# A change to a kernel

A Trainium2 kernel in Tile for eight cores. Each change is traced through the code before it is run; then its result is given, and at the end why.

## The inputs

From the reference program:

~~~python
D_MODEL = 2048
BATCH = 1
SEQ = 512
DEPTH = 1
HEAD_DIM = 128
N_HEADS_A = 8
N_HEADS_B = 8
D_A = N_HEADS_A * HEAD_DIM
D_B = N_HEADS_B * HEAD_DIM
D_MIX = D_A + D_B
Q_RANK = 512
IDX_HEADS = 16
IDX_DIM = 64
TOPK_MAX = 256
N_BUCKETS = 32
MAX_DISTANCE = 128
Q_BLOCK = 128
N_GROUPS = 4
EXPERTS_PER_GROUP = 8
N_EXPERTS = N_GROUPS * EXPERTS_PER_GROUP
EXPERT_TOPK = 2
D_EXPERT = 512
MOE_BLOCK = 128
N_MOD = 6
EPS = 1e-6
IN_COLS = (Q_RANK, HEAD_DIM, HEAD_DIM, IDX_DIM, IDX_HEADS, D_B, D_B, D_B)
D_IN = sum(IN_COLS)
kernel_name = "hymba_dsa_stickbreak_hmoe_layer"
_drawn_inputs = setup_float32
def setup_float32(seed: int = 0) -> dict:
    key = jax.random.key(0)
    ks = jax.random.split(key, 24)
    f = jnp.float32
    nrm = lambda k, shape, s: jax.random.normal(k, shape, f) * s
    L, D = DEPTH, D_MODEL
    return {
        "x": nrm(ks[0], (BATCH, SEQ, D), 1.0),
        "c": nrm(ks[1], (BATCH, D), 1.0),
        "w_mod": nrm(ks[2], (L, D, N_MOD * D), 0.5 * D ** -0.5),
        "b_mod": nrm(ks[3], (L, N_MOD * D), 0.02),
        "ln1_g": 1.0 + nrm(ks[4], (L, D), 0.02),
        "w_in": nrm(ks[5], (L, D, D_IN), D ** -0.5),
        "q_norm_g": 1.0 + nrm(ks[6], (L, Q_RANK), 0.02),
        "w_q_up": nrm(ks[7], (L, Q_RANK, D_A + IDX_HEADS * IDX_DIM), Q_RANK ** -0.5),
        "q_gain": 1.0 + nrm(ks[8], (L, HEAD_DIM), 0.02),
        "k_gain": 1.0 + nrm(ks[9], (L, HEAD_DIM), 0.02),
        "rel_bias": nrm(ks[10], (N_BUCKETS, N_HEADS_A), 0.5),
        "gn_a": 1.0 + nrm(ks[11], (L, D_A), 0.02),
        "gn_b": 1.0 + nrm(ks[12], (L, D_B), 0.02),
        "w_out": nrm(ks[13], (L, D_MIX, D), D_MIX ** -0.5),
        "ln2_g": 1.0 + nrm(ks[14], (L, D), 0.02),
        "router_g": nrm(ks[15], (L, D, N_GROUPS), D ** -0.5),
        "router_e": nrm(ks[16], (L, D, N_EXPERTS), D ** -0.5),
        "w_gate": nrm(ks[17], (L, N_EXPERTS, D, D_EXPERT), D ** -0.5),
        "w_up": nrm(ks[18], (L, N_EXPERTS, D, D_EXPERT), D ** -0.5),
        "w_down": nrm(ks[19], (L, N_EXPERTS, D_EXPERT, D), D_EXPERT ** -0.5),
    }
def setup_float32(seed=0):
    import zlib
    import numpy as np
    out = dict(_drawn_inputs(seed))
    spreads = {}
    factors = {'ln1_g': 4.006,
     'q_norm_g': 4.74,
     'q_gain': 8.0,
     'k_gain': 8.0,
     'gn_a': 8.0,
     'gn_b': 7.873,
     'ln2_g': 4.507}
    for name, (base, spread) in spreads.items():
        noise = np.random.default_rng([zlib.crc32(name.encode()), seed]).standard_normal(out[name].shape)
        drawn = base * np.exp(spread * noise) if base else spread * noise
        out[name] = __import__('jax').numpy.asarray(drawn.astype(out[name].dtype))
    for name, factor in factors.items():
        out[name] = (out[name] * factor).astype(out[name].dtype)
    return out
def setup_inputs():
    return {k: jnp.asarray(v).astype(jnp.bfloat16) for k, v in setup_float32(0).items()}
~~~

## The kernel

This version passes the check below. Parts that the changes do not touch are left out, as marked.

~~~python
import math
from contextlib import ExitStack
import numpy as np
import ml_dtypes
import concourse.bass as bass
from concourse import mybir
F32 = mybir.dt.float32
BF16 = mybir.dt.bfloat16
AF = mybir.ActivationFunctionType
ALU = mybir.AluOpType
AX = mybir.AxisListType
ALL = ("core_a", "core_b", "hbm")
GROUPS = [list(range(8))]
P = 128
NEG = -1.0e30
CAP = 64
EPS = 1e-6
LNEXP = "natural_log_exp_and_others"
def input_shard_spec():
    return {
        "w_gate": (None, ALL, None, None),
        "w_up": (None, ALL, None, None),
        "w_down": (None, ALL, None, None),
    }
def _bucket(dist):
    d = np.maximum(dist, 1).astype(np.float32)
    v = np.log(d / np.float32(16)).astype(np.float32) / np.float32(math.log(8.0))
    large = 16 + (v * np.float32(16)).astype(np.int32)
    large = np.minimum(large, 31)
    return np.where(dist < 16, dist, large)
# ... lines 31 to 62 left out
def kernel(tc, ins, outs):
    nc = tc.nc
    out = outs[0]
    V, A, G, T = nc.vector, nc.scalar, nc.gpsimd, nc.tensor
# ... lines 67 to 71 left out
    f2_d = nc.dram_tensor("bias_rows", [8, 576], BF16)
    ET = mybir.EngineType
    es = ExitStack()
    with es:
        big = es.enter_context(tc.sbuf_pool(name="big", bufs=6))
        exp_ = es.enter_context(tc.sbuf_pool(name="ex", bufs=2))
        cst = es.enter_context(tc.sbuf_pool(name="cst", bufs=1))
# ... lines 79 to 83 left out
        def bigt(name, shape, dt=BF16):
            return big.tile(shape, dt, name=name, tag="big")
        def ext(name, shape, dt=BF16):
            return exp_.tile(shape, dt, name=name, tag="ex")
        def ps(name="ps"):
            return psum.tile([P, 512], F32, name=name, tag="ps")
        def psb(name="psb"):
            return psum.tile([P, 1024], BF16, name=name, tag="ps")
        def w2(name):
            return wk.tile([P, 512], F32, name=name, tag="w2", bufs=4)
        def b1(name):
            return wk.tile([P, 512], BF16, name=name, tag="b1", bufs=7)
        def k2(name, shape, dt=BF16):
            return wk.tile(shape, dt, name=name, tag="k2", bufs=9)
        def sub(hi_of, hi, lo):
            return V.tensor_tensor(lo, hi_of, hi, op=ALU.subtract)
        def after(dma, gate):
            tc.add_manual_dep(dma.ins, gate.ins.name, mybir.DependencyInfo(mybir.DependencyClass.Sync, mybir.DependencyReason.DATA), reason="pace the loads")
        def weave(*gens):
            gens = list(gens)
            while gens:
                for g in list(gens):
                    if next(g, "end") == "end":
                        gens.remove(g)
        A.preload_act_table_set(LNEXP)
        def small(name, ap, shape):
            t = cst.tile(shape, BF16, name=name)
            nc.sync.dma_start(out=t[:], in_=ap)
            return t
# ... lines 113 to 120 left out
        bmod = cst.tile([P, 6, 2], BF16, name="bmod")
        ln1 = cst.tile([P, 8, 2], BF16, name="ln1")
# ... lines 123 to 125 left out
        rel = cst.tile([33, 8], BF16, name="rel")
        V.memset(rel[:], 1.0)
        nc.sync.dma_start(out=rel[0:32, :], in_=ins["rel_bias"][:, :])
        oh = wk.tile([33, 1024], BF16, name="oh", tag="k2", bufs=9)
# ... lines 130 to 142 left out
        cfs = cst.tile([P, 3 * P + 64], F32, name="cfs")
        nc.sync.dma_start(out=cfs[:], in_=cf_d[:, :])
        I32, SWAP, ONES = (cfs[:, j * P:(j + 1) * P] for j in range(3))
        PAIR = cbs[:, 9 * P + CAP:9 * P + CAP + 64]
        FOLD = cfs[:, 3 * P:3 * P + 64]
        cm = {n: cbs[:, j * P:(j + 1) * P] for j, n in enumerate(B16)}
        I16, ONES16 = cm["ident"], cm["ones"]
        IOTA = cbs[:, 9 * P:9 * P + CAP]
# ... lines 151 to 159 left out
        def load_wq(c0):
            return [nc.sync.dma_start(out=wq[r * 16:(r + 1) * 16, :, c0:c0 + 1024], in_=ins["w_q_up"][0][r * 64:(r + 1) * 64, c0:c0 + 1024].rearrange("(j p) c -> p j c", p=16))
                    for r in range(8)]
# ... lines 163 to 165 left out
        qd = wk.tile([P, 2, 8, P], BF16, name="qd")
        G.memset(qd[:], 0.0)
        epsb = cst.tile([P, 1], F32, name="epsb")
        V.memset(epsb[:], EPS)
        oneb = cst.tile([P, 1], F32, name="oneb")
        V.memset(oneb[:], 1.0)
        gvec = cst.tile([P, 1], F32, name="gvec")
        V.memset(gvec[:], 1.0)
        def rstd_act(ssq, n, dst):
            A.activation(dst, ssq, AF.Ln, bias=epsb[:dst.shape[0], 0:1], scale=1.0 / n)
            return A.activation(dst, dst, AF.Exp, scale=-0.5)
        cs = cst.tile([P, 16], F32, name="cs")
        cu = cst.tile([P, 16], F32, name="cu")
# ... lines 179 to 183 left out
        c2 = cst.tile([P, 16, 2], BF16, name="c2")
        V.tensor_copy(c2[:, :, 0], cu[:])
        sub(cu[:], c2[:, :, 0], c2[:, :, 1])
        def matvec(w, dst, bsl):
            pm = ps("pm")
            for v in range(2):
                for m in range(2):
                    for k in range(16):
                        i = (v * 2 + m) * 2
                        T.matmul(pm[:, i:i + 2], w[:, k, v, m::2], c2[:, k, :], start=(k == 0), stop=(k == 15))
            V.tensor_reduce(dst.rearrange("p v m -> p (v m)"), pm[:, 0:8].rearrange("p (i t) -> p i t", t=2), axis=AX.X, op=ALU.add)
            V.tensor_tensor(dst, dst, bsl, op=ALU.add)
        xT = ext("xT", [P, 16, 512])
        def x_tr(i):
            for hf in range(2):
                pt = psb("pxt")
                for k8 in range(8):
                    k = hf * 8 + k8
                    r, m = k // 2, k % 2
                    T.transpose(pt[:, k8 * P:(k8 + 1) * P], xr[:, i, r * 256 + m:(r + 1) * 256:2], I16)
                (V.tensor_copy if hf else A.copy)(xT[:, hf * 8:hf * 8 + 8, i * P:(i + 1) * P], pt[:].rearrange("p (k t) -> p k t", k=8))
        mo = cst.tile([P, 5], F32, name="mo")
# ... lines 206 to 208 left out
        modA = cst.tile([P, 8, 5], F32, name="modA")
        with tc.collective(replica_groups=GROUPS, shared_outs=[modA[:]], sems=1) as cc:
            inc = cc.remote_dma_broadcast_einops(modA[:], mo[:], remote_sem=cc.sems[0], repeat="R p f -> S p R f")
            cc.wait_inc(cc.sems[0], inc, acquire=[modA[:]])
        x_tr(0)
        F = wk.tile([8, 1024], BF16, name="F", tag="k2", bufs=9)
# ... lines 215 to 219 left out
        A1 = cst.tile([P, 8, 2], F32, name="A1")
        V.scalar_tensor_tensor(A1[:], modA[:, :, 2:4], 1.0, ln1[:], op0=ALU.add, op1=ALU.mult)
        A1f = A1[:].rearrange("p r m -> p (r m)")
        sh = cst.tile([P, 16, 2], BF16, name="sh")
# ... lines 224 to 231 left out
        R1 = k2("R1", [P, 512], F32)
        pr = ps("pr")
        sc = 128.0 ** -0.5
        pbq = ps("pbq")
        bqk = cst.tile([P, 3], F32, name="bqk")
        ppj = [None] * 3
        gates = {}
        def qb_bias(j):
            for k in range(16):
                T.matmul(pbq[:, 2 * j:2 * j + 2], wraw[:, k, 106 + j * P:106 + (j + 1) * P], sh[:, k, :], start=(k == 0), stop=(k == 15))
        def qb_scale(j, ks):
            c_ = slice(106 + j * P, 106 + (j + 1) * P)
            for k in ks:
                A.activation(whi[:, k, j * P:(j + 1) * P], wraw[:, k, c_], AF.Copy, scale=A1f[:, k:k + 1])
            for k in ks:
                V.scalar_tensor_tensor(wraw[:, k, c_], wraw[:, k, c_], A1f[:, k:k + 1], whi[:, k, j * P:(j + 1) * P], op0=ALU.mult, op1=ALU.subtract)
        def qb_lo(j, k0):
            c_ = slice(106 + j * P, 106 + (j + 1) * P)
            ks = slice(k0, k0 + 4)
            pv_ = k2("vlo", [P, 4, P], F32)
            G.tensor_tensor(out=pv_[:], in0=wraw[:, ks, c_], in1=A1f[:, ks].unsqueeze(2).to_broadcast([P, 4, P]), op=ALU.mult)
            G.tensor_tensor(out=wraw[:, ks, c_], in0=pv_[:], in1=whi[:, ks, j * P:(j + 1) * P], op=ALU.subtract)
        def qb_hi(j, ks):
            for k in ks:
                A.activation(whi[:, k, j * P:(j + 1) * P], wraw[:, k, 106 + j * P:106 + (j + 1) * P], AF.Copy, scale=A1f[:, k:k + 1])
                if k % 4 == 3:
                    qb_lo(j, k - 3)
        def qb_mm(j, ks):
            if ppj[j] is None:
                ppj[j] = ps(f"pp{j}")
            nl = 2
            for k in ks:
                for l in range(nl):
                    w_ = whi[:, k, j * P:(j + 1) * P] if l == 0 else wraw[:, k, 106 + j * P:106 + (j + 1) * P]
                    g_ = T.matmul(ppj[j][:], w_, xT[:, k, :], start=(k == 0 and l == 0), stop=(k == 15 and l == nl - 1))
            return g_
        hl = []
        def evac(j):
            t = w2(f"ev{j}")
            if j == 0:
                V.scalar_tensor_tensor(t[:], ppj[j][:], sc, R1[:], op0=ALU.mult, op1=ALU.mult)
            else:
                V.tensor_tensor(t[:], ppj[j][:], R1[:], op=ALU.mult)
            h_, l_ = b1(f"h{j}"), b1(f"l{j}")
            A.activation(h_[:], t[:], AF.Identity, bias=bqk[:, j:j + 1])
            V.scalar_tensor_tensor(l_[:], t[:], bqk[:, j:j + 1], h_[:], op0=ALU.add, op1=ALU.subtract)
            hl.append((h_, l_))
        NS = 106
        wsh = wk.tile([P, 16, NS], BF16, name="wsh", tag="wsh")
# ... lines 281 to 283 left out
        for l in range(2):
            T.matmul(pr[:], ONES16, ddb[:, l, :], start=(l == 0), stop=(l == 1))
        pps = ps("pps")
        def sh_scale(ks):
            for k in ks:
                A.activation(wsh[:, k, :], wraw[:, k, 0:NS], AF.Copy, scale=A1f[:, k:k + 1])
                V.scalar_tensor_tensor(wraw[:, k, 0:NS], wraw[:, k, 0:NS], A1f[:, k:k + 1], wsh[:, k, :], op0=ALU.mult, op1=ALU.subtract)
        def sh_mm(i, ks):
            ts = slice(i * P, (i + 1) * P)
            for k in ks:
                T.matmul(pps[0:NS, ts], wsh[:, k, :], xT[:, k, ts], start=(k == 0), stop=False)
                T.matmul(pps[0:NS, ts], wraw[:, k, 0:NS], xT[:, k, ts], start=False, stop=(k == 15))
        bsh = cst.tile([P, 2], F32, name="bsh")
        sh_scale(range(8))
        sh_mm(0, range(8))
        x_tr(1)
        sh_scale(range(8, 16))
        sh_mm(0, range(8, 16))
        x_tr(2)
        sh_mm(1, range(16))
        x_tr(3)
        V.tensor_reduce(bsh[0:NS, 0:1], pbs[0:NS, 0:2], axis=AX.X, op=ALU.add)
        V.tensor_copy(gvec[0:64, :], gq[:])
        V.tensor_tensor(bsh[0:NS, 1:2], bsh[0:NS, 0:1], gvec[0:NS, :], op=ALU.mult)
        rstd_act(pr[:], 2048.0, R1[:])
        sh_mm(2, range(16))
        qb_bias(0)
        sh_mm(3, range(16))
        for h in range(8):
            src = bass.AP(f2_d[:, :].tensor, h * 576, [[1, 64], [1, 512]])
            nc.gpsimd.dma_start(out=biasT[(h % 2) * 64:(h % 2) * 64 + 64, h // 2, :], in_=src)
        qb_scale(0, range(6))
        shr = k2("shr", [P, 512], F32)
        shs = k2("shs", [P, 2, 512])
        tsh = w2("tsh")
        V.tensor_tensor(tsh[0:NS, :], pps[0:NS, :], R1[0:NS, :], op=ALU.mult)
        A.activation(shs[0:NS, 0, :], tsh[0:NS, :], AF.Identity, scale=gvec[0:NS, 0:1], bias=bsh[0:NS, 1:2])
        V.tensor_scalar(shr[0:NS, :], tsh[0:NS, :], bsh[0:NS, 0:1], None, op0=ALU.add)
        V.scalar_tensor_tensor(shs[0:NS, 1, :], shr[0:NS, :], gvec[0:NS, 0:1], shs[0:NS, 0, :], op0=ALU.mult, op1=ALU.subtract)
        sqc = b1("sqc")
        A.activation(sqc[0:64, :], shr[0:64, :], AF.Square)
        qb_mm(0, range(4))
        psc = ps("psc")
        T.matmul(psc[0:1, :], ONES16[0:64, 0:1], sqc[0:64, :], start=True, stop=True)
        sqr1 = k2("sqr1", [1, 512], F32)
        A.copy(sqr1[:], psc[0:1, :])
        cq = wk.tile([P, 4, 2, 64], BF16, name="cq")
        ki = k2("ki", [P, 2, 512])
        wi = wk.tile([16, 64], F32, name="wi")
        ka = k2("ka", [P, 512], F32)
        va = k2("va", [P, 2, 512])
        sc8 = wk.tile([8, 64], F32, name="sc8")
        with tc.collective(replica_groups=GROUPS, shared_outs=[cq[:], ki[:], wi[:], ka[:], va[:], sc8[:]], sems=2) as cc:
# ... lines 337 to 347 left out
            inc1 += cc.remote_dma_broadcast_einops(sc8[:], sqr1[:].rearrange("p (s t) -> p s t", s=8), remote_sem=s1, rearrange="R p S t -> S (R p) t")
            cc.wait_inc(s0, inc, acquire=[cq[:], ki[:], wi[:]])
            cc.wait_inc(s1, inc1, acquire=[ka[:], va[:], sc8[:]])
        with nc.allow_non_contiguous_dma(reason="small vectors"):
            qgn = small("qgn", ins["q_gain"][0].rearrange("(p o) -> p o", o=1), [P, 1])
# ... lines 353 to 356 left out
            rout = cst.tile([P, 2, 36], BF16, name="rout")
# ... lines 358 to 362 left out
        def load_expert(pool_tile, i, gate=None):
            e, which = order[i]
            name = ("w_gate", "w_up", "w_down")[which]
            shape = [P, 16, 512] if which < 2 else [P, 4, 2048]
            t = pool_tile(f"ew{e}{which}", shape)
            for q in range(4):
                if which < 2:
                    src = ins[name][0, e].rearrange("(r p m) c -> p r (m c)", r=8, m=2)[:, 2 * q:2 * q + 2]
                    dst = t[:].rearrange("p (r m) c -> p r (m c)", m=2)[:, 2 * q:2 * q + 2]
                else:
                    cs_ = slice(q * 512, q * 512 + 512)
                    src = ins[name][0, e].rearrange("(p k) c -> p k c", k=4)[:, :, cs_]
                    dst = t[:, :, cs_]
                d = nc.sync.dma_start(out=dst, in_=src)
                if gate is not None:
                    after(d, gate)
                if len(pieces) >= 3:
                    after(d, pieces[-3])
                pieces.append(d)
            ew[e, which] = t
        qb_scale(0, range(6, 16))
        qb_mm(0, range(4, 10))
        gates["e1"] = qb_mm(0, range(10, 14))
        qb_bias(1)
        V.tensor_reduce(bqk[:, 0:2], pbq[:, 0:4].rearrange("p (j t) -> p j t", t=2), axis=AX.X, op=ALU.add)
        V.tensor_scalar(bqk[:, 0:1], bqk[:, 0:1], sc, None, op0=ALU.mult)
        def qup(half, q4):
            pq = ps("pq")
            for c4 in range(4):
                c0 = half * 1024 + (q4 * 4 + c4) * P
                for l in range(2):
                    for j in range(4):
                        gates["qup"] = T.matmul(pq[:, c4 * 64:(c4 + 1) * 64], wq[:, j, c0:c0 + P], cq[:, j, l, :], start=(j == 0 and l == 0), stop=(j == 3 and l == 1))
            return pq
        for q4 in range(2):
            pq = qup(1, q4)
            for par in range(2):
                hp = slice(par * 64, par * 64 + 64)
                c_ = slice(q4 * 4, q4 * 4 + 4)
                pv_ = pq[hp, 0:256].rearrange("p (c t) -> p c t", c=4)
                A.copy(qd[hp, 0, c_, hp], pv_)
                sub(pv_, qd[hp, 0, c_, hp], qd[hp, 1, c_, hp])
        for m in range(2):
# ... lines 406 to 411 left out
        wo = wk.tile([P, 16, 256], BF16, name="wo")
        nc.sync.dma_start(out=wo[:], in_=ins["w_out"][0].rearrange("(k p) c -> p k c", p=P)[:, :, own])
        load_expert(bigt, 0)
        load_expert(bigt, 1)
        pw = ps("pw")
        for par in range(2):
            T.matmul(pw[par * 64:par * 64 + 64, 0:8], wi[:], I32[0:16, par:16:2], start=True, stop=True)
        wsc = wk.tile([P, 8], F32, name="wsc")
        V.tensor_copy(wsc[:], pw[:, 0:8])
        acc2 = None
        for ct in range(8):
            px = ps("px")
            for n_, (ql_, kl_) in enumerate(((0, 0), (0, 1), (1, 0))):
                T.matmul(px[:], qd[:, ql_, ct, :], ki[:, kl_, :], start=(n_ == 0), stop=(n_ == 2))
            rl = w2("rl")
            A.activation(rl[:], px[:], AF.Relu)
            if ct == 3:
                sqk = w2("sqk")
                A.activation(sqk[:], ka[:], AF.Square)
            qb_hi(1, [ct])
            nacc = k2("acc2", [P, 512], F32)
            if ct == 0:
                V.tensor_scalar(nacc[:], rl[:], wsc[:, 0:1], None, op0=ALU.mult)
            else:
                V.scalar_tensor_tensor(nacc[:], rl[:], wsc[:, ct:ct + 1], acc2[:], op0=ALU.mult, op1=ALU.add)
            acc2 = nacc
        pcm = ps("pcm")
        for a in range(2):
            T.matmul(pcm[a * 64:a * 64 + 64, 0:256], cm["flip"][0:64, 0:64], biasT[0:64, 0, a * 256:a * 256 + 256], start=True, stop=True)
        cmask = wk.tile([P, 256], F32, name="cmask")
        V.tensor_scalar(cmask[:], pcm[:, 0:256], -1.0e29, NEG, op0=ALU.is_lt, op1=ALU.mult)
        pac = ps("pac")
        for a in range(2):
            T.matmul(pac[a * 64:a * 64 + 64, 0:256], FOLD, acc2[:, a * 256:a * 256 + 256], start=True, stop=True)
        acc = wk.tile([P, 256], F32, name="acc")
        V.tensor_tensor(acc[:], pac[:, 0:256], cmask[:], op=ALU.add)
        work = wk.tile([P, 256], F32, name="work")
        top = wk.tile([P, 128], F32, name="top")
        nmh = wk.tile([P, 256], BF16, name="nmh")
        thr = cst.tile([P, 1], F32, name="thr")
        g2s = cst.tile([P, 1], F32, name="g2s")
        epq = wk.tile([P, 64], F32, name="epq")
        qan = k2("qan", [P, 2, 512])
        kan = k2("kan", [P, 2, 512])
        vaT = k2("vaT", [P, 2, 4, P])
        modB = cst.tile([P, 4, 2], F32, name="modB")
        A2 = cst.tile([P, 2], F32, name="A2")
        s2 = cst.tile([P, 2, 2], BF16, name="s2")
        e3 = cst.tile([P, 38], F32, name="e3")
        xTo = k2("xTo", [P, 2, 512])
        gb32 = cst.tile([P, 1], F32, name="gb32")
        def mod_b(j):
            matvec(wmB[j], modB[:, 2 * j:2 * j + 2, :], bmod[:, 2 + 2 * j:4 + 2 * j, :])
        def topk(r):
            cur = acc if r == 0 else work
            V.max(top[:, r * 8:(r + 1) * 8], cur[:])
            if r < 15:
                V.match_replace(work[:], top[:, r * 8:(r + 1) * 8], cur[:], -3.0e38)
        pnq, pqs, rdq = {}, {}, {}
        def q_sq(q4):
            sq_ = w2("sqq")
            A.activation(sq_[:, 0:256], pqs[q4][:, 0:256], AF.Square)
            pnq[q4] = ps("pnq")
            T.matmul(pnq[q4][:, 0:256], ONES, sq_[:, 0:256], start=True, stop=True)
        def q_rd(q4):
            rd = rdq[q4] = w2("rdq")
            V.scalar_tensor_tensor(rd[:, 0:256].rearrange("p (h t) -> p h t", h=4), pnq[q4][:, 0:256].rearrange("p (h t) -> p h t", h=4), 1.0 / 128.0,
                                   epq[:].unsqueeze(1).to_broadcast([P, 4, 64]), op0=ALU.mult, op1=ALU.add)
            A.activation(rd[:, 0:256], rd[:, 0:256], AF.Ln)
            A.activation(rd[:, 0:256], rd[:, 0:256], AF.Exp, scale=-0.5)
        def q_fin(q4):
            rd, qs_ = rdq[q4], slice(q4 * 256, q4 * 256 + 256)
            V.scalar_tensor_tensor(rd[:, 0:256], pqs[q4][:, 0:256], g2s[:, 0:1], rd[:, 0:256], op0=ALU.mult, op1=ALU.mult)
            A.copy(qan[:, 0, qs_], rd[:, 0:256])
            G.tensor_tensor(out=qan[:, 1, qs_], in0=rd[:, 0:256], in1=qan[:, 0, qs_], op=ALU.subtract)
        topk(0)
        V.tensor_scalar(g2s[:], qgn[:], sc, None, op0=ALU.mult)
        V.tensor_tensor(g2s[:], g2s[:], kgn[:], op=ALU.mult)
        pe8 = ps("pe8")
        T.matmul(pe8[:, 0:64], ONES[0:8, :], sc8[:], start=True, stop=True)
        pnk = ps("pnk")
        T.matmul(pnk[:], ONES, sqk[:], start=True, stop=True)
        V.tensor_scalar(epq[:], pe8[:, 0:64], EPS / 512.0, EPS * EPS, op0=ALU.mult, op1=ALU.add)
        topk(1)
        pqs[0] = qup(0, 0)
        pqs[1] = qup(0, 1)
        rdk = w2("rdk")
        rstd_act(pnk[:], 128.0, rdk[:])
        G.tensor_tensor(out=rdk[:], in0=ka[:], in1=rdk[:], op=ALU.mult)
        q_sq(0)
        q_sq(1)
        topk(2)
        qb_hi(1, range(8, 12))
        topk(3)
        topk(4)
        qb_mm(0, range(14, 16))
        q_rd(0)
        A.copy(kan[:, 0, :], rdk[:])
        G.tensor_tensor(out=kan[:, 1, :], in0=rdk[:], in1=kan[:, 0, :], op=ALU.subtract)
        topk(5)
        q_rd(1)
        topk(6)
        qb_hi(1, range(12, 16))
        qb_mm(1, range(16))
        q_fin(0)
        topk(7)
        q_fin(1)
        topk(8)
        V.tensor_reduce(bqk[:, 0:2], pbq[:, 0:4].rearrange("p (j t) -> p j t", t=2), axis=AX.X, op=ALU.add)
        V.tensor_scalar(bqk[:, 0:1], bqk[:, 0:1], sc, None, op0=ALU.mult)
        topk(9)
        pva = psb("pva")
        for l in range(2):
            for i in range(4):
                T.transpose(pva[:, (l * 4 + i) * P:(l * 4 + i + 1) * P], va[:, l, i * P:(i + 1) * P], I16)
        qb_bias(2)
        V.tensor_copy(gb32[:], gnb[:])
        topk(10)
        qb_hi(2, range(8))
        A.copy(vaT[:].rearrange("p l i d -> p (l i d)"), pva[:])
        topk(11)
        qb_hi(2, range(8, 16))
        topk(12)
        V.tensor_reduce(bqk[:, 2:3], pbq[:, 4:6].rearrange("p (j t) -> p j t", t=2), axis=AX.X, op=ALU.add)
        for r in range(13, 16):
            topk(r)
        V.tensor_copy(xTo[:], xT[:, bass.ds(pid * 2, 2), :])
        qb_mm(2, range(4))
        vbT = k2("vbT", [P, 2, 4, P])
        obs = k2("obs", [P, 2, 512])
        sqbr = k2("sqbr", [1, 512], F32)
        spx = wk.tile([P, 2, 1280], BF16, name="spx", tag="wsh")
        oas = k2("oas", [P, 2, 2, 4, 64])
        rab = k2("rab", [P, 8, 64], F32)
        rao = wk.tile([P, 64], F32, name="rao")
        sb8 = k2("sb8", [8, 512], F32)
        sph, spl, al, zz = {}, {}, {}, {}
        off = {3: 0, 2: 128, 1: 384, 0: 768}
        def zmm(i):
            (qh, ql), (kh, kl) = hl[0], hl[1]
            z = zz[i] = ps(f"z{i}")
            ks = slice(i * P, (i + 1) * P)
            for n_, (l, r) in enumerate(((kh, qh), (kh, ql), (kl, qh))):
                if n_ == 2:
                    T.matmul(z[:, i * P:(i + 1) * P], I16, cm["nmask"], start=False, stop=False, skip_group_check=True)
                T.matmul(z[:, i * P:512], l[:, ks], r[:, i * P:512], start=(n_ == 0), stop=(n_ == 2))
        def soft_plus(i):
            n = 512 - 128 * i
            az = w2("az")
            A.activation(az[:, 0:n], zz[i][:, i * P:512], AF.Abs)
            A.activation(az[:, 0:n], az[:, 0:n], AF.Exp, scale=-1.0)
            A.activation(az[:, 0:n], az[:, 0:n], AF.Ln, bias=oneb[:, 0:1])
            V.scalar_tensor_tensor(az[:, 0:n], zz[i][:, i * P:512], 0.0, az[:, 0:n], op0=ALU.max, op1=ALU.add)
            sph[i], spl[i] = (spx[:, l, off[i]:off[i] + n] for l in range(2))
            V.tensor_copy(sph[i], az[:, 0:n])
            sub(az[:, 0:n], sph[i], spl[i])
        def fin_(i):
            n = 512 - 128 * i
            z = zz[i]
            for j in range(3, i - 1, -1):
                for q_, s_ in enumerate((sph[j], spl[j])):
                    T.matmul(z[:, j * P:512], cm["ntri"] if j == i else cm["nones"], s_, start=False,
                             stop=(j == i and q_ == 1), skip_group_check=True)
            al[i] = wk.tile([P, 2, n], BF16, name=f"al{i}")
            af = w2("af")
            A.activation(af[:, 0:n], z[:, i * P:512], AF.Exp)
            A.copy(al[i][:, 0, :], af[:, 0:n])
            sub(af[:, 0:n], al[i][:, 0, :], al[i][:, 1, :])
        st_ = {}
        def s1(j):
            pl = ps("pl")
            js = slice(j * P, (j + 1) * P)
            T.matmul(pl[:], qan[:, 0, js], kan[:, 0, :], start=True, stop=False)
            T.matmul(pl[:], qan[:, 0, js], kan[:, 1, :], start=False, stop=False)
            T.matmul(pl[:], qan[:, 1, js], kan[:, 0, :], start=False, stop=False)
            T.matmul(pl[:], cm["flip"], biasT[:, j, :], start=False, stop=False)
            st_[j] = pl
        def s1m(j):
            pl = st_[j]
            for a in range(2):
                T.matmul(pl[:, a * 256:a * 256 + 256], cm[f"sel{a}"], nmh[:], start=False, stop=(a == 1))
        def sm2(j):
            pl = st_[j]
            mx = wk.tile([P, 1], F32, name="mx", tag="mx", bufs=4)
            sm = wk.tile([P, 1], F32, name="sm", tag="sm", bufs=4)
            V.tensor_reduce(mx[:], pl[:], axis=AX.X, op=ALU.max, negate=True)
            pe = b1("pe")
            A.activation(pe[:], pl[:], AF.Exp, bias=mx[:, 0:1], accum_out=sm[:, 0:1])
            st_[j] = [pe, sm]
        def s3(j):
            pe, sm = st_[j]
            V.reciprocal(sm[:], sm[:])
            dg = wk.tile([P, P], BF16, name="dg", tag="dg", bufs=2)
            V.tensor_scalar(dg[:], I16, sm[:, 0:1], None, op0=ALU.mult)
            ptt = ps("ptt")
            for i in range(4):
                T.matmul(ptt[:, i * P:(i + 1) * P], pe[:, i * P:(i + 1) * P], dg[:], start=True, stop=True)
            pT = b1("pT")
            (V.tensor_copy if j % 2 else A.copy)(pT[:], ptt[:])
            st_[j] = pT
        def s4(j):
            pT = st_[j]
            poa = ps("poa")
            for i in range(4):
                for l in range(2):
                    T.matmul(poa[:, 0:P], vaT[:, l, i, :], pT[:, i * P:(i + 1) * P], start=(i == 0 and l == 0), stop=(i == 3 and l == 1))
            og_ = wk.tile([P, 2, 64], F32, name="og_", tag="og_", bufs=2)
            V.tensor_tensor(og_[:], poa[:, 0:P].rearrange("p (h t) -> p h t", h=2), gna[:, 2 * j:2 * j + 2].unsqueeze(2).to_broadcast([P, 2, 64]), op=ALU.mult)
            g_, h0 = j // 2, (j % 2) * 2
            A.copy(oas[:, g_, 0, h0:h0 + 2, :], og_[:])
            sub(og_[:], oas[:, g_, 0, h0:h0 + 2, :], oas[:, g_, 1, h0:h0 + 2, :])
            sqo = wk.tile([P, P], F32, name="sqo", tag="sqo", bufs=3)
            A.activation(sqo[:], poa[:, 0:P], AF.Square)
            st_[j] = sqo
        psa_ = []
        def s5(j):
            if not psa_:
                psa_.append(ps("psa"))
            for s_ in range(2):
                T.matmul(psa_[0][:, 0:64], ONES, st_[j][:, s_ * 64:s_ * 64 + 64], start=(j == 0 and s_ == 0), stop=(j == 3 and s_ == 1))
        s1(0)
        s1(1)
        psw = ps("psw")
        T.matmul(psw[:, 0:128], SWAP, top[:], start=True, stop=True)
        mrg = wk.tile([P, 130], F32, name="mrg")
        V.tensor_tensor(mrg[:, 0:127], top[:, 0:127], psw[:, 126::-1], op=ALU.min)
        V.tensor_copy(mrg[:, 127:128], top[:, 127:128])
        V.tensor_copy(mrg[:, 128:129], psw[:, 127:128])
        V.tensor_reduce(thr[:], mrg[:, 0:129], axis=AX.X, op=ALU.max)
        V.tensor_scalar(nmh[:], acc[:], thr[:, 0:1], NEG, op0=ALU.is_lt, op1=ALU.mult)
        es3.close()
# ... lines 643 to 657 left out
        sm2(3)
        zmm(0)
        s4(1)
        soft_plus(0)
        s3(2)
        zmm(1)
        s5(0)
        s4(2)
        s5(1)
        soft_plus(1)
        s3(3)
        qb_mm(2, range(4, 16))
        s4(3)
        s5(2)
        s5(3)
        rstd_act(psa_[0][:, 0:64], 1024.0, rao[:])
        evac(2)
        zmm(2)
        zmm(3)
        mod_b(0)
        mod_b(1)
        pv = psb("pv")
        for l, v_ in enumerate(hl[2]):
            for i in range(4):
                T.transpose(pv[:, (l * 4 + i) * P:(l * 4 + i + 1) * P], v_[:, i * P:(i + 1) * P], I16)
        soft_plus(2)
        A.copy(vbT[:].rearrange("p l i d -> p (l i d)"), pv[:])
        soft_plus(3)
        fin_(3)
        V.scalar_tensor_tensor(A2[:], modB[:, 2, :], 1.0, ln2[:], op0=ALU.add, op1=ALU.mult)
        V.tensor_copy(s2[:, :, 0], modB[:, 1, :])
        sub(modB[:, 1, :], s2[:, :, 0], s2[:, :, 1])
        V.tensor_copy(e3[:, 0:2], modB[:, 1, :])
        prb = ps("prb")
        for m in range(2):
            for l in range(2):
                T.matmul(prb[:, 0:36], s2[:, m, l:l + 1].to_broadcast([P, P]), rout[:, m, :], start=(m == 0 and l == 0), stop=(m == 1 and l == 1))
        V.tensor_copy(e3[:, 2:38], prb[:, 0:36])
        fin_(2)
        fin_(1)
        fin_(0)
        pob = ps("pob")
        for i in range(4):
            for n_, (l, la) in enumerate(((0, 0), (0, 1), (1, 0))):
                T.matmul(pob[:, i * P:512], vbT[:, l, i, :], al[i][:, la, :], start=(i == 0 and n_ == 0), stop=(i == 3 and n_ == 2))
        A.activation(obs[:, 0, :], pob[:], AF.Copy, scale=gb32[:, 0:1])
        V.scalar_tensor_tensor(obs[:, 1, :], pob[:], gb32[:, 0:1], obs[:, 0, :], op0=ALU.mult, op1=ALU.subtract)
        sqb = b1("sqb")
        A.activation(sqb[:], pob[:], AF.Square)
        psb1 = ps("psb1")
        T.matmul(psb1[0:1, :], ONES16[:, 0:1], sqb[:], start=True, stop=True)
        A.copy(sqbr[:], psb1[0:1, :])
        for i in range(2, 5):
            load_expert(bigt, i)
        es3.close()
        es3.enter_context(tc.manual_schedule(engines={ET.PE, ET.Activation, ET.DVE, ET.SP}))
        e3g = cst.tile([P, 8, 38], F32, name="e3g")
        oag = ext("oag", [P, 2, 8, 512])
        obg = ext("obg", [P, 2, 8, 512])
        with tc.collective(replica_groups=GROUPS, shared_outs=[oag[:], rab[:], obg[:], sb8[:], e3g[:]], sems=4) as cc:
            ag = "R p f -> S p R f"
            incs = [cc.remote_dma_broadcast_einops(oag[:, g], oas[:, g].rearrange("p l h t -> p (l h t)"), remote_sem=cc.sems[g], repeat=ag) for g in range(2)]
            incs[1] += cc.remote_dma_broadcast_einops(rab[:], rao[:], remote_sem=cc.sems[1], repeat=ag)
            incs += [cc.remote_dma_broadcast_einops(obg[:, l], obs[:, l], remote_sem=cc.sems[2 + l], repeat=ag) for l in range(2)]
            incs[3] += cc.remote_dma_broadcast_einops(sb8[:], sqbr[:], remote_sem=cc.sems[3], repeat="R p f -> S (R p) f")
            incs[3] += cc.remote_dma_broadcast_einops(e3g[:], e3[:], remote_sem=cc.sems[3], repeat=ag)
            for n_, acq in enumerate(([oag[:, 0]], [oag[:, 1], rab[:]], [obg[:, 0]], [obg[:, 1], sb8[:], e3g[:]])):
                cc.wait_inc(cc.sems[n_], incs[n_], acquire=acq)
        pA = [ps(f"pA{m}") for m in range(2)]
        for g in range(2):
            for m in range(2):
                for h4 in range(4):
                    for l in range(2):
                        o0 = l * 256 + h4 * 64
                        T.matmul(pA[m][:], wo[:, g * 4 + h4, m::2], oag[:, g, :, o0:o0 + 64],
                                 start=(g == 0 and h4 == 0 and l == 0), stop=(g == 1 and h4 == 3 and l == 1))
        x1 = cst.tile([P, 2, 512], F32, name="x1")
        RAf = rab[:].rearrange("p r t -> p (r t)")
        for m in range(2):
            V.scalar_tensor_tensor(x1[:, m, :], pA[m][:], modB[:, 0, m:m + 1], RAf, op0=ALU.mult, op1=ALU.mult)
            V.tensor_tensor(x1[:, m, :], x1[:, m, :], xTo[:, m, :], op=ALU.add)
        rbias = cst.tile([P, 36], F32, name="rbias")
        V.tensor_reduce(rbias[:], e3g[:, :, 2:38].rearrange("p r c -> p c r"), axis=AX.X, op=ALU.add)
        pB = [ps(f"pB{m}") for m in range(2)]
        for l in range(2):
            if l == 1:
                pnb = ps("pnb")
                T.matmul(pnb[:], ONES[0:8, :], sb8[:], start=True, stop=True)
                RB = w2("RB")
                rstd_act(pnb[:], 1024.0, RB[:])
            for m in range(2):
                for h in range(8):
                    g_ = T.matmul(pB[m][:], wo[:, 8 + h, m::2], obg[:, l, h, :], start=(h == 0 and l == 0), stop=(h == 7 and l == 1))
                    gates.setdefault("pB", g_)
        load_expert(bigt, 5, gates["pB"])
# ... lines 753 to 755 left out
        h2r = cst.tile([P, 2, 4, P], BF16, name="h2r")
        prt = ps("prt")
        for m in range(2):
            t = w2("ta")
            V.scalar_tensor_tensor(t[:], pB[m][:], modB[:, 0, m:m + 1], RB[:], op0=ALU.mult, op1=ALU.mult)
            V.tensor_tensor(x1[:, m, :], x1[:, m, :], t[:], op=ALU.add)
# ... lines 762 to 775 left out
        part = cst.tile([P, 148], F32, name="part")
        V.tensor_copy(part[:], prt[:, 0:148])
        partg = wk.tile([P, 8, 148], F32, name="partg", tag="wsh")
        h2a = ext("h2a", [P, 2, 8, 512])
        with tc.collective(replica_groups=GROUPS, shared_outs=[partg[:], h2a[:]], sems=3) as cc:
            i0 = cc.remote_dma_broadcast_einops(partg[:], part[:], remote_sem=cc.sems[0], repeat="R p f -> S p R f")
            im = [cc.remote_dma_broadcast_einops(h2a[:, m], h2r[:, m].rearrange("p b c -> p (b c)"), remote_sem=cc.sems[1 + m], repeat="R p f -> S p R f") for m in range(2)]
            cc.wait_inc(cc.sems[0], i0, acquire=[partg[:]])
            for m in range(2):
                cc.wait_inc(cc.sems[1 + m], im[m], acquire=[h2a[:, m]])
        lgs = cst.tile([P, 148], F32, name="lgs")
        V.tensor_reduce(lgs[:], partg[:].rearrange("p r c -> p c r"), axis=AX.X, op=ALU.add)
# ... lines 788 to 790 left out
        def big2(name, shape):
            return wk2.tile(shape, BF16, name=name, tag="big2", bufs=2)
# ... lines 793 to 796 left out
        r2 = cst.tile([P, 4], F32, name="r2")
        rstd_act(lgs[:, 144:148], 2048.0, r2[:])
        lg = wk2.tile([P, 4, 36], F32, name="lg")
        V.tensor_tensor(lg[:], lgs[:, 0:144].rearrange("p (b c) -> p b c", b=4), r2[:].unsqueeze(2).to_broadcast([P, 4, 36]), op=ALU.mult)
        V.tensor_tensor(lg[:], lg[:], rbias[:].unsqueeze(1).to_broadcast([P, 4, 36]), op=ALU.add)
        st = wk2.tile([P, 8, 4], F32, name="st")
        mg, sg, se, den = (st[:, j, :] for j in range(4))
        V.tensor_reduce(mg, lg[:, :, 0:4], axis=AX.X, op=ALU.max)
        e4 = wk2.tile([P, 4, 4], F32, name="e4")
# ... lines 806 to 809 left out
        og = wk2.tile([P, 4, 4], F32, name="og")
        V.tensor_tensor(og[:], lg[:, :, 0:4], mgb, op=ALU.is_ge)
        l48 = wk2.tile([P, 4, 4, 8], F32, name="l48", tag="xtt", bufs=2)
        ogb = og[:].unsqueeze(3).to_broadcast([P, 4, 4, 8])
        V.tensor_tensor(l48[:], lg[:, :, 4:36].rearrange("p b (g e) -> p b g e", g=4), ogb, op=ALU.mult)
        ls = wk2.tile([P, 4, 8], F32, name="ls")
        V.tensor_reduce(ls[:], l48[:].rearrange("p b g e -> p b e g"), axis=AX.X, op=ALU.add)
        m8 = wk2.tile([P, 4, 8], F32, name="m8")
        for b in range(4):
            V.max(m8[:, b, :], ls[:, b, :])
        ex8 = wk2.tile([P, 4, 8], F32, name="ex8")
        V.tensor_tensor(ex8[:], ls[:], m8[:, :, 0:1].to_broadcast([P, 4, 8]), op=ALU.subtract)
        A.activation(ex8[:], ex8[:], AF.Exp)
        se8 = wk2.tile([P, 4, 8], F32, name="se8")
# ... lines 824 to 826 left out
        V.tensor_tensor(den, se, sg, op=ALU.mult)
        V.reciprocal(den, den)
        V.tensor_tensor(ex8[:], ex8[:], den.unsqueeze(2).to_broadcast([P, 4, 8]), op=ALU.mult)
        gd = wk2.tile([P, 4, 32], F32, name="gd")
        V.tensor_tensor(gd[:].rearrange("p b (g e) -> p b g e", g=4), ogb, ex8[:].unsqueeze(2).to_broadcast([P, 4, 4, 8]), op=ALU.mult)
        mk32 = wk2.tile([P, 4, 32], BF16, name="mk32", tag="xtt", bufs=2)
# ... lines 833 to 836 left out
        cmx = cst.tile([1, 1], mybir.dt.int32, name="cmx")
        V.tensor_reduce(cmx[:], pcn[0:1, 0:32], axis=AX.X, op=ALU.max)
        ga = wk2.tile([P, 4, 4], F32, name="ga")
        V.tensor_copy(ga[:], gd[:, :, bass.ds(pid * 4, 4)])
        mk = wk2.tile([P, 4, 4], BF16, name="mk")
# ... lines 842 to 846 left out
        pos = wk2.tile([P, 16], F32, name="pos")
        V.scalar_tensor_tensor(pos[:], pc[:, 0:16], 1.0, mk[:].rearrange("p b e -> p (b e)"), op0=ALU.add, op1=ALU.mult)
        V.tensor_scalar(pos[:], pos[:], -1.0, None, op0=ALU.add)
        sel = wk2.tile([P, 16, CAP], BF16, name="sel")
        V.tensor_tensor(sel[:], IOTA.unsqueeze(1).to_broadcast([P, 16, CAP]), pos[:].unsqueeze(2).to_broadcast([P, 16, CAP]), op=ALU.is_equal)
        selv = sel[:].rearrange("p (b e) c -> p b (e c)", b=4)
        r2b = cst.tile([P, 2, 4], BF16, name="r2b")
# ... lines 854 to 859 left out
        rsl = wk2.tile([P, 256], F32, name="rsl")
        A.copy(rsl[:], prs[:, 0:256])
        XT = wk2.tile([P, 16, 256], BF16, name="XT")
        for m in range(2):
            for r in range(8):
# ... lines 865 to 868 left out
                t = wk2.tile([P, 256], F32, name="xtt", tag="xtt", bufs=2)
                V.tensor_tensor(t[:], pxt[:, 0:256], rsl[:], op=ALU.mult)
                A.activation(XT[:, k, :], t[:], AF.Identity, bias=e3g[:, r, m:m + 1])
        gah = wk2.tile([P, 4, 2, 4], BF16, name="gah")
        V.tensor_copy(gah[:, :, 0, :], ga[:])
        sub(ga[:], gah[:, :, 0, :], gah[:, :, 1, :])
        ST = wk2.tile([P, 2, 512], BF16, name="ST")
        gsl = wk2.tile([P, 2], F32, name="gsl")
# ... lines 877 to 888 left out
        ysb = [wk2.tile([P, 2048], BF16, name=f"ysb{pr_}") for pr_ in range(2)]
        for pr_ in range(2):
# ... lines 891 to 899 left out
            si = wk2.tile([P, 512], F32, name="si", tag="si", bufs=1)
            A.activation(si[:], pg_[:], AF.Silu)
            ub = wk2.tile([P, 512], BF16, name="ub", tag="ub", bufs=1)
# ... lines 903 to 906 left out
            uT = wk2.tile([P, 512], BF16, name="uT", tag="uT", bufs=1)
            V.tensor_copy(uT[:], put[:, 0:512])
            for n4 in range(4):
                py = ps("py")
# ... lines 911 to 919 left out
        Y = ext("Y", [P, 2, 8, 512])
# ... lines 921 to 926 left out
        def finish(Y, Yr, new_fin):
            with tc.collective(replica_groups=GROUPS, shared_outs=[Yr[:]], sems=2) as cc:
                inc = [cc.remote_dma_broadcast_einops(Yr[:, m], Y[:, m], remote_sem=cc.sems[m], rearrange="R p S f -> S p R f") for m in range(2)]
                for m in range(2):
                    cc.wait_inc(cc.sems[m], inc[m], acquire=[Yr[:, m]])
            orow = wk2.tile([P, 4, P, 2], BF16, name="orow")
            for m in range(2):
# ... lines 934 to 936 left out
                obt = wk2.tile([P, 512], BF16, name="obt", tag="obt", bufs=2)
# ... lines 938 to 945 left out
            with tc.collective(replica_groups=GROUPS, shared_outs=[fin[:]], sems=2) as cc:
                inc = [cc.remote_dma_broadcast_einops(fin[:, g], orf[:, g], remote_sem=cc.sems[g], repeat="R p f -> S p R f") for g in range(2)]
                for g in range(2):
                    cc.wait_inc(cc.sems[g], inc[g], acquire=[fin[:, g]])
            for g in range(2):
                for b in range(2):
# ... lines 952 to 955 left out
        with tc.If(most > CAP):
# ... lines 957 to 960 left out
            with tc.collective(replica_groups=GROUPS, shared_outs=[Hh[:]], sems=1) as cc:
                inc = 0
                for m in range(2):
                    inc += cc.remote_dma_broadcast_einops(Hh[:, m], hx[:, m], remote_sem=cc.sems[0], repeat="R p f -> S p R f")
                cc.wait_inc(cc.sems[0], inc, acquire=[Hh[:]])
            def row(dst, cols):
                pw_ = ps("row")
                for b in range(4):
                    for l in range(2):
                        T.matmul(pw_[:, b * P:(b + 1) * P], cols(b, l).to_broadcast([P, P]), I16, start=(l == 0), stop=(l == 1))
                V.tensor_copy(dst, pw_[:])
            rg = big.tile([P, 2, 512], F32, name="rg", tag="big")
# ... lines 973 to 978 left out
            U = big2("U", [P, 4, 4, 512])
            wd = []
            for e in range(4):
# ... lines 982 to 990 left out
                for q in range(4):
# ... lines 992 to 995 left out
                    si = wk2.tile([P, 512], F32, name="si", tag="si", bufs=1)
# ... lines 997 to 1008 left out
def x_in_rows(ins, i):
    return ins["x"][0][i * P:(i + 1) * P, :]
~~~

## The check

Each version is built for the chip and then run in the instruction-level simulator with its race detector on. The run must end, and the outputs must be finite and agree with the reference within bounds. A version can fail by a data race, a semaphore race, a deadlock, NaN or inf, wrong values, a read of memory that it has not written, or a refusal by the build. The simulator fills memory that was never written with NaN and refuses most reads of bytes that still belong to an earlier tile. Tile gives a tile its slot at its first write; tiles of one tag take their slots in the order in which the code first writes them, while other ready work may be reordered; a deadlock over slots is found when the kernel is built.

## Change 1, to the kernel above

~~~diff
--- before.py
+++ after.py
@@ -294,18 +294,17 @@
                 T.matmul(pps[0:NS, ts], wsh[:, k, :], xT[:, k, ts], start=(k == 0), stop=False)
                 T.matmul(pps[0:NS, ts], wraw[:, k, 0:NS], xT[:, k, ts], start=False, stop=(k == 15))
         bsh = cst.tile([P, 2], F32, name="bsh")
-        sh_scale(range(8))
+        sh_scale(range(16))
         sh_mm(0, range(8))
         x_tr(1)
-        sh_scale(range(8, 16))
         sh_mm(0, range(8, 16))
+        rstd_act(pr[:], 2048.0, R1[:])
         x_tr(2)
         sh_mm(1, range(16))
         x_tr(3)
         V.tensor_reduce(bsh[0:NS, 0:1], pbs[0:NS, 0:2], axis=AX.X, op=ALU.add)
         V.tensor_copy(gvec[0:64, :], gq[:])
         V.tensor_tensor(bsh[0:NS, 1:2], bsh[0:NS, 0:1], gvec[0:NS, :], op=ALU.mult)
-        rstd_act(pr[:], 2048.0, R1[:])
         sh_mm(2, range(16))
         qb_bias(0)
         sh_mm(3, range(16))
@@ -382,8 +381,9 @@
             ew[e, which] = t
         qb_scale(0, range(6, 16))
         qb_mm(0, range(4, 10))
+        qb_bias(1)
+        qb_hi(1, range(12))
         gates["e1"] = qb_mm(0, range(10, 14))
-        qb_bias(1)
         V.tensor_reduce(bqk[:, 0:2], pbq[:, 0:4].rearrange("p (j t) -> p j t", t=2), axis=AX.X, op=ALU.add)
         V.tensor_scalar(bqk[:, 0:1], bqk[:, 0:1], sc, None, op0=ALU.mult)
         def qup(half, q4):
@@ -425,10 +425,6 @@
                 T.matmul(px[:], qd[:, ql_, ct, :], ki[:, kl_, :], start=(n_ == 0), stop=(n_ == 2))
             rl = w2("rl")
             A.activation(rl[:], px[:], AF.Relu)
-            if ct == 3:
-                sqk = w2("sqk")
-                A.activation(sqk[:], ka[:], AF.Square)
-            qb_hi(1, [ct])
             nacc = k2("acc2", [P, 512], F32)
             if ct == 0:
                 V.tensor_scalar(nacc[:], rl[:], wsc[:, 0:1], None, op0=ALU.mult)
@@ -487,56 +483,54 @@
         topk(0)
         V.tensor_scalar(g2s[:], qgn[:], sc, None, op0=ALU.mult)
         V.tensor_tensor(g2s[:], g2s[:], kgn[:], op=ALU.mult)
+        sqk = w2("sqk")
+        A.activation(sqk[:], ka[:], AF.Square)
         pe8 = ps("pe8")
         T.matmul(pe8[:, 0:64], ONES[0:8, :], sc8[:], start=True, stop=True)
+        pqs[0] = qup(0, 0)
+        pqs[1] = qup(0, 1)
+        qb_hi(1, range(12, 16))
+        V.tensor_scalar(epq[:], pe8[:, 0:64], EPS / 512.0, EPS * EPS, op0=ALU.mult, op1=ALU.add)
+        topk(1)
         pnk = ps("pnk")
         T.matmul(pnk[:], ONES, sqk[:], start=True, stop=True)
-        V.tensor_scalar(epq[:], pe8[:, 0:64], EPS / 512.0, EPS * EPS, op0=ALU.mult, op1=ALU.add)
-        topk(1)
-        pqs[0] = qup(0, 0)
-        pqs[1] = qup(0, 1)
+        q_sq(0)
+        q_sq(1)
         rdk = w2("rdk")
         rstd_act(pnk[:], 128.0, rdk[:])
         G.tensor_tensor(out=rdk[:], in0=ka[:], in1=rdk[:], op=ALU.mult)
-        q_sq(0)
-        q_sq(1)
+        qb_mm(0, range(14, 16))
         topk(2)
-        qb_hi(1, range(8, 12))
+        qb_bias(2)
+        qb_hi(2, range(4))
         topk(3)
         topk(4)
-        qb_mm(0, range(14, 16))
+        qb_mm(1, range(16))
         q_rd(0)
         A.copy(kan[:, 0, :], rdk[:])
-        G.tensor_tensor(out=kan[:, 1, :], in0=rdk[:], in1=kan[:, 0, :], op=ALU.subtract)
         topk(5)
         q_rd(1)
         topk(6)
-        qb_hi(1, range(12, 16))
-        qb_mm(1, range(16))
+        qb_hi(2, range(4, 8))
         q_fin(0)
         topk(7)
         q_fin(1)
+        G.tensor_tensor(out=kan[:, 1, :], in0=rdk[:], in1=kan[:, 0, :], op=ALU.subtract)
         topk(8)
-        V.tensor_reduce(bqk[:, 0:2], pbq[:, 0:4].rearrange("p (j t) -> p j t", t=2), axis=AX.X, op=ALU.add)
+        V.tensor_reduce(bqk[:], pbq[:, 0:6].rearrange("p (j t) -> p j t", t=2), axis=AX.X, op=ALU.add)
         V.tensor_scalar(bqk[:, 0:1], bqk[:, 0:1], sc, None, op0=ALU.mult)
         topk(9)
+        qb_hi(2, range(8, 16))
         pva = psb("pva")
         for l in range(2):
             for i in range(4):
                 T.transpose(pva[:, (l * 4 + i) * P:(l * 4 + i + 1) * P], va[:, l, i * P:(i + 1) * P], I16)
-        qb_bias(2)
         V.tensor_copy(gb32[:], gnb[:])
         topk(10)
-        qb_hi(2, range(8))
         A.copy(vaT[:].rearrange("p l i d -> p (l i d)"), pva[:])
-        topk(11)
-        qb_hi(2, range(8, 16))
-        topk(12)
-        V.tensor_reduce(bqk[:, 2:3], pbq[:, 4:6].rearrange("p (j t) -> p j t", t=2), axis=AX.X, op=ALU.add)
-        for r in range(13, 16):
+        for r in range(11, 16):
             topk(r)
         V.tensor_copy(xTo[:], xT[:, bass.ds(pid * 2, 2), :])
-        qb_mm(2, range(4))
         vbT = k2("vbT", [P, 2, 4, P])
         obs = k2("obs", [P, 2, 512])
         sqbr = k2("sqbr", [1, 512], F32)
@@ -575,7 +569,7 @@
             al[i] = wk.tile([P, 2, n], BF16, name=f"al{i}")
             af = w2("af")
             A.activation(af[:, 0:n], z[:, i * P:512], AF.Exp)
-            A.copy(al[i][:, 0, :], af[:, 0:n])
+            V.tensor_copy(al[i][:, 0, :], af[:, 0:n])
             sub(af[:, 0:n], al[i][:, 0, :], al[i][:, 1, :])
         st_ = {}
         def s1(j):
@@ -631,6 +625,7 @@
                 T.matmul(psa_[0][:, 0:64], ONES, st_[j][:, s_ * 64:s_ * 64 + 64], start=(j == 0 and s_ == 0), stop=(j == 3 and s_ == 1))
         s1(0)
         s1(1)
+        qb_mm(2, range(4))
         psw = ps("psw")
         T.matmul(psw[:, 0:128], SWAP, top[:], start=True, stop=True)
         mrg = wk.tile([P, 130], F32, name="mrg")
@@ -666,14 +661,14 @@
         s5(1)
         soft_plus(1)
         s3(3)
+        zmm(2)
+        zmm(3)
         qb_mm(2, range(4, 16))
         s4(3)
         s5(2)
         s5(3)
         rstd_act(psa_[0][:, 0:64], 1024.0, rao[:])
         evac(2)
-        zmm(2)
-        zmm(3)
         mod_b(0)
         mod_b(1)
         pv = psb("pv")
@@ -704,9 +699,6 @@
         V.scalar_tensor_tensor(obs[:, 1, :], pob[:], gb32[:, 0:1], obs[:, 0, :], op0=ALU.mult, op1=ALU.subtract)
         sqb = b1("sqb")
         A.activation(sqb[:], pob[:], AF.Square)
-        psb1 = ps("psb1")
-        T.matmul(psb1[0:1, :], ONES16[:, 0:1], sqb[:], start=True, stop=True)
-        A.copy(sqbr[:], psb1[0:1, :])
         for i in range(2, 5):
             load_expert(bigt, i)
         es3.close()
@@ -724,6 +716,7 @@
             for n_, acq in enumerate(([oag[:, 0]], [oag[:, 1], rab[:]], [obg[:, 0]], [obg[:, 1], sb8[:], e3g[:]])):
                 cc.wait_inc(cc.sems[n_], incs[n_], acquire=acq)
         pA = [ps(f"pA{m}") for m in range(2)]
+        psb1 = ps("psb1")
         for g in range(2):
             for m in range(2):
                 for h4 in range(4):
@@ -731,6 +724,9 @@
                         o0 = l * 256 + h4 * 64
                         T.matmul(pA[m][:], wo[:, g * 4 + h4, m::2], oag[:, g, :, o0:o0 + 64],
                                  start=(g == 0 and h4 == 0 and l == 0), stop=(g == 1 and h4 == 3 and l == 1))
+                    if g == 0 and h4 == 1 and m == 1:
+                        T.matmul(psb1[0:1, :], ONES16[:, 0:1], sqb[:], start=True, stop=True)
+                        A.copy(sqbr[:], psb1[0:1, :])
         x1 = cst.tile([P, 2, 512], F32, name="x1")
         RAf = rab[:].rearrange("p r t -> p (r t)")
         for m in range(2):
~~~

### Trace

1. The hunks in order.
 - Hunk 1: `sh_scale(range(16))` runs in one go; `rstd_act(pr[:], 2048.0, R1[:])` moves ahead of `x_tr(2)`. Touches `wsh`, `wraw`, PSUM `pr`, and `R1` (tag k2).
 - Hunk 2: `qb_bias(1)` moves ahead of `qb_mm(0, range(10, 14))`, and `qb_hi(1, range(12))` follows it. Touches `pbq`, `whi`, `wraw`, `vlo` (k2).
 - Hunk 3: the `sqk` block and `qb_hi(1, [ct])` leave the `ct` loop.
 - Hunk 4: `sqk`, `pqs`, `pnk`, `q_sq`, `qb_mm(0/1)`, `qb_bias(2)` and `qb_hi(2)` are reordered among the `topk` rounds; one `tensor_reduce` fills all of `bqk`; the second half of `kan` comes later; `qb_mm(2, range(4))` leaves.
 - Hunk 5: `al[i][:, 0, :]` is copied by VectorE.
 - Hunk 6: `qb_mm(2, range(4))` lands after `s1(1)`.
 - Hunk 7: `zmm(2)` and `zmm(3)` move ahead of `qb_mm(2, range(4, 16))`.
 - Hunk 8: the matmul into `psb1` and `A.copy(sqbr[:], psb1[0:1, :])` are removed from before the collective.
 - Hunks 9 and 10: `psb1` is made after the collective, and its matmul and the copy to `sqbr` sit inside the `pA` loop.

2. Hunk 1: does `sh_mm` still read scaled weights? `sh_scale` writes `wsh[:, k, :]` and then the low part into `wraw[:, k, 0:NS]` for k = 0..15, all before `sh_mm(0, range(8))`. `pr` is complete after the two `ddb` matmuls with `stop=(l == 1)`, which stand before `pps`. `R1` is first read at `tsh`, later in the code. `R1` remains the next k2 tile written, before `shs` and `shr`. Closed.

3. Hunk 2: does `qb_bias(1)` read raw weights? It reads `wraw[:, k, 234:362]`. `qb_lo(1, k0)` overwrites those columns with the low part. The order is now `qb_bias(1)`, then `qb_hi(1, range(12))`, so the bias matmuls read the raw values. For k = 3, 7, 11 `qb_lo` runs with k0 = 0, 4, 8. Each makes one `vlo` tile, F32 [P, 4, 128], 2048 bytes per partition, freed by its second G instruction. k2 has 9 slots; `R1`, `ki`, `ka` and `va` stay live here, so `vlo` gets its slots. GpSimd operands are SBUF only. Closed.

4. Coverage of k after hunks 3 and 4: j = 1 gets `range(12)` and `range(12, 16)`, all before `qb_mm(1, range(16))`. j = 2 gets `range(4)`, `range(4, 8)` and `range(8, 16)`, all before the first `qb_mm(2, range(4))`. `qb_mm(0, ...)` covers 0-3, 4-9, 10-13 and 14-15, with start at k = 0 and stop at k = 15. Each group of four reaches `k % 4 == 3`. `qb_bias(2)` precedes `qb_hi(2, range(4))`, so its columns are raw. No gap.

5. Is `bqk` right? The first reduce of `pbq[:, 0:4]` comes after `qb_bias(1)`. The new one reads `pbq[:, 0:6]` as [P, 3, 2] and writes [P, 3], after `qb_bias(2)`. It rewrites column 0 unscaled, and the next line multiplies it by `sc`, so the scale is applied once. The `start` in `qb_bias(2)` clears has_written bits over the bank but not data, as the Trainium skill's PSUM page says, and the groups for j = 0 and 1 are finished. Their sums survive. Closed.

6. w2 has 4 slots. New order: `sqk`, `sqq`, `sqq`, `rdk`, `rdq`, `rdq`. `sqk` ends at the `pnk` matmul, and each `sqq` at its `pnq` matmul. `rdk` now lives past `q_fin(1)`, beside two `rdq`: three live of four. `kan[:, 1, :]` still precedes `s1(0)`, its first reader. `sqk` is written before the `pnk` matmul. No cycle.

7. PSUM slots, with the pool's size in a left-out line; 8 is the most the hardware gives. Near `qb_mm(1)` the live tiles are `pbq`, `pp0`, two `pq`, `pnk`, two `pnq` and `pp1`: 8. `pnk` is released by `rstd_act` and `pe8` by `epq`, neither of which needs `pp1`. At hunk 7: four z tiles, `pp2` and `psa`, leaving two for `ptt(3)` and `poa(3)`. `ptt(3)` is freed by the `pT` copy and z0..z3 wait for `fin_`, which needs none of the later banks. With 8 slots this does not lock; the unseen pool line and the lines around `sm2(3)` prevent a full proof.

8. Hunk 5: `al[i]` low part still subtracts the written high part, both on VectorE, SBUF F32 to BF16. Legal, and ordered by tile dependencies.

9. Hunks 8 to 10: who writes `sqbr` before the collective sends it? The send is `incs[3] += cc.remote_dma_broadcast_einops(sb8[:], sqbr[:], remote_sem=cc.sems[3], repeat="R p f -> S (R p) f")`. The tile is made by `sqbr = k2("sqbr", [1, 512], F32)`, which is only a call and gives no bytes. The sole printed writer is `A.copy(sqbr[:], psb1[0:1, :])`. In the old code it stood before `for i in range(2, 5)`. In the new code it stands at g = 0, m = 1, h4 = 1 of the `pA` loop, after the whole `with tc.collective(...)` block.

10. Can scheduling put the copy ahead of the send? Dependencies are traced in code order, so the send is a read with no earlier write, and the later copy is a write after that read, held behind the send. The copy can only be later. Further, `manual_schedule` is entered for PE and Activation before the collective, which gives no reason to hoist it.

11. Might an unseen line write it? Lines 643 to 657 lie before `sm2(3)`, and `pob`, from which the sum of squares comes, is formed well after them. A correct value of `sqbr` cannot exist there. Nothing printed between `pob` and the send writes it now.

12. Consequence: the 512 floats (2048 bytes, partition 0) that each core broadcasts to `sb8` are unwritten, or are bytes of whichever k2 tile had the slot before. `sb8` then feeds `T.matmul(pnb[:], ONES[0:8, :], sb8[:], ...)`, then `RB`, `x1` and all later values. The read itself is met first. A refusal at build is the alternative form, or a slot cycle if the send must wait for the first write while that write waits for the send.

13. Remaining: `sqb` (b1, 7 slots) merely lives longer, and the psb1 matmul into its own bank with start and stop is legal. Neither matters beside step 9.

14. Weighing: steps 2 to 8 leave no found fault. Step 9 is certain on every schedule: the broadcast of `sqbr` precedes its only write. The forecast is a failure by reading memory not written or belonging to an earlier tile, with a build-time refusal or slot deadlock as the lesser possibilities.

Verdict before the run: it reads memory that it has not written, or goes out of bounds (chance of passing: 3 in 100).

### Result

The version read memory that it had not written, or went out of bounds.

~~~text
concourse.bass_interp.WorkerFailure: Worker process crashed during simulation: 3 (exit code 1), 4 (exit code 1), 5 (exit code 1), 6 (exit code 1)
Worker 3 raised RuntimeError: Attempt to read data for sbuf tensor sqbr_1163 (id: 112) accessed memory that's potentially conflicting with
- qan_916 (line 97, id: 90)
(The other workers' errors are in this exception's `raised`, and on stderr.)
~~~

## Why change 1 failed

Another version passed the same check. Against the failing version:

~~~diff
--- before.py
+++ after.py
@@ -538,6 +538,8 @@
         oas = k2("oas", [P, 2, 2, 4, 64])
         rab = k2("rab", [P, 8, 64], F32)
         rao = wk.tile([P, 64], F32, name="rao")
+        e3g = cst.tile([P, 8, 38], F32, name="e3g")
+        ag = "R p f -> S p R f"
         sb8 = k2("sb8", [8, 512], F32)
         sph, spl, al, zz = {}, {}, {}, {}
         off = {3: 0, 2: 128, 1: 384, 0: 768}
@@ -668,6 +670,12 @@
         s5(2)
         s5(3)
         rstd_act(psa_[0][:, 0:64], 1024.0, rao[:])
+        oag = ext("oag", [P, 2, 8, 512])
+        with tc.collective(replica_groups=GROUPS, shared_outs=[oag[:], rab[:]], sems=2) as cc:
+            incs = [cc.remote_dma_broadcast_einops(oag[:, g], oas[:, g].rearrange("p l h t -> p (l h t)"), remote_sem=cc.sems[g], repeat=ag) for g in range(2)]
+            incs[1] += cc.remote_dma_broadcast_einops(rab[:], rao[:], remote_sem=cc.sems[1], repeat=ag)
+            for n_, acq in enumerate(([oag[:, 0]], [oag[:, 1], rab[:]])):
+                cc.wait_inc(cc.sems[n_], incs[n_], acquire=acq)
         evac(2)
         mod_b(0)
         mod_b(1)
@@ -703,30 +711,27 @@
             load_expert(bigt, i)
         es3.close()
         es3.enter_context(tc.manual_schedule(engines={ET.PE, ET.Activation, ET.DVE, ET.SP}))
-        e3g = cst.tile([P, 8, 38], F32, name="e3g")
-        oag = ext("oag", [P, 2, 8, 512])
+        pA = [ps(f"pA{m}") for m in range(2)]
+        def pa_mm(g, m):
+            for h4 in range(4):
+                for l in range(2):
+                    o0 = l * 256 + h4 * 64
+                    T.matmul(pA[m][:], wo[:, g * 4 + h4, m::2], oag[:, g, :, o0:o0 + 64],
+                             start=(g == 0 and h4 == 0 and l == 0), stop=(g == 1 and h4 == 3 and l == 1))
+        pa_mm(0, 0)
+        psb1 = ps("psb1")
+        T.matmul(psb1[0:1, :], ONES16[:, 0:1], sqb[:], start=True, stop=True)
+        A.copy(sqbr[:], psb1[0:1, :])
         obg = ext("obg", [P, 2, 8, 512])
-        with tc.collective(replica_groups=GROUPS, shared_outs=[oag[:], rab[:], obg[:], sb8[:], e3g[:]], sems=4) as cc:
-            ag = "R p f -> S p R f"
-            incs = [cc.remote_dma_broadcast_einops(oag[:, g], oas[:, g].rearrange("p l h t -> p (l h t)"), remote_sem=cc.sems[g], repeat=ag) for g in range(2)]
-            incs[1] += cc.remote_dma_broadcast_einops(rab[:], rao[:], remote_sem=cc.sems[1], repeat=ag)
-            incs += [cc.remote_dma_broadcast_einops(obg[:, l], obs[:, l], remote_sem=cc.sems[2 + l], repeat=ag) for l in range(2)]
-            incs[3] += cc.remote_dma_broadcast_einops(sb8[:], sqbr[:], remote_sem=cc.sems[3], repeat="R p f -> S (R p) f")
-            incs[3] += cc.remote_dma_broadcast_einops(e3g[:], e3[:], remote_sem=cc.sems[3], repeat=ag)
-            for n_, acq in enumerate(([oag[:, 0]], [oag[:, 1], rab[:]], [obg[:, 0]], [obg[:, 1], sb8[:], e3g[:]])):
+        with tc.collective(replica_groups=GROUPS, shared_outs=[obg[:], sb8[:], e3g[:]], sems=2) as cc:
+            incs = [cc.remote_dma_broadcast_einops(obg[:, l], obs[:, l], remote_sem=cc.sems[l], repeat=ag) for l in range(2)]
+            incs[1] += cc.remote_dma_broadcast_einops(sb8[:], sqbr[:], remote_sem=cc.sems[1], repeat="R p f -> S (R p) f")
+            incs[1] += cc.remote_dma_broadcast_einops(e3g[:], e3[:], remote_sem=cc.sems[1], repeat=ag)
+            for n_, acq in enumerate(([obg[:, 0]], [obg[:, 1], sb8[:], e3g[:]])):
                 cc.wait_inc(cc.sems[n_], incs[n_], acquire=acq)
-        pA = [ps(f"pA{m}") for m in range(2)]
-        psb1 = ps("psb1")
-        for g in range(2):
-            for m in range(2):
-                for h4 in range(4):
-                    for l in range(2):
-                        o0 = l * 256 + h4 * 64
-                        T.matmul(pA[m][:], wo[:, g * 4 + h4, m::2], oag[:, g, :, o0:o0 + 64],
-                                 start=(g == 0 and h4 == 0 and l == 0), stop=(g == 1 and h4 == 3 and l == 1))
-                    if g == 0 and h4 == 1 and m == 1:
-                        T.matmul(psb1[0:1, :], ONES16[:, 0:1], sqb[:], start=True, stop=True)
-                        A.copy(sqbr[:], psb1[0:1, :])
+        pa_mm(0, 1)
+        pa_mm(1, 0)
+        pa_mm(1, 1)
         x1 = cst.tile([P, 2, 512], F32, name="x1")
         RAf = rab[:].rearrange("p r t -> p (r t)")
         for m in range(2):
~~~

The broadcast `cc.remote_dma_broadcast_einops(sb8[:], sqbr[:], remote_sem=cc.sems[3], repeat="R p f -> S (R p) f")` reads `sqbr` before anything has written it. Change 1 moved its only printed writer, `A.copy(sqbr[:], psb1[0:1, :])`, from before the collective into the `pA` loop after it. Dependencies follow code order, so the send has no producer to wait for and the copy becomes a write after that read. `sqbr = k2("sqbr", [1, 512], F32)` takes no slot by itself; by the stated Tile rule the slot comes at the first write. The message shows the send's source bytes conflicting with `qan`, another k2 tile. Whether `qan` was still live, or had merely been the last owner, the message does not say.

The repair puts `pa_mm(0, 0)`, the `psb1` matmul and the `sqbr` copy ahead of a second collective that carries `obg`, `sb8` and `e3g`. To keep some `pA` work in front of it, it sends `oag` and `rab` in an earlier collective, with `e3g` and `ag` declared earlier. The send then follows its write: a cure, not a silenced check.

A chip would be harmed: by the code, foreign bytes go to all cores' `sb8`, then through `pnb` into `RB` and `x1`.

The trace in hindsight. The forecast was right. Step 9 decided it, by finding the only printed writer after the send. Step 7 gives an upper bound, not the count in code order, where it lists "two `pq`, `pnk`, two `pnq` and `pp1`: 8" with `pbq` and `pp0`: as a tally of live tiles at `qb_mm(1)` it overstates, since `pnk` is last read by `rstd_act(pnk[:], 128.0, rdk[:])`, which the code writes before that call, leaving 7 in code order. Steps 7 and 11 leaned on left-out lines, the pool's size and lines 643 to 657. The run settles step 12's doubt: neither a build refusal nor a slot deadlock came first, and the bytes conflicted with those of `qan`. The passing version keeps the reordering of steps 2 to 8, so it settles that this reordering does no harm under the build and the simulator.

To carry over. When a change moves a producer into work placed after a collective, check for every source of that collective's sends that its last write still stands above the send in the code.
